# A change to a kernel

A Trainium2 kernel in raw Bass. Each change is traced through the code before it is run; then its result is given, and at the end why.

## The inputs

From the reference program:

~~~python
D_MODEL = 2048
BATCH = 1
SEQ = 256
DEPTH = 1
GLA_HEADS = 4
GLA_DK = 256
GLA_DV = 512
GLA_GATE_RANK = 16
GLA_GATE_TEMP = 16.0
GLA_CHUNK = 64
DSA_HEADS = 16
DSA_HEAD_DIM = 128
IDX_HEADS = 16
IDX_DIM = 64
DSA_TOPK = 256
DSA_QBLOCK = 128
MEM_LEN = 256
XATTN_HEADS = 4
XATTN_HEAD_DIM = D_MODEL // XATTN_HEADS
PEER_HEADS = 8
PEER_NKEYS = 128
PEER_NEXPERTS = PEER_NKEYS * PEER_NKEYS
PEER_KEY_DIM = 256
PEER_HALF = PEER_KEY_DIM // 2
PEER_TOPK = 16
PEER_BLOCK = 64
ROPE_THETA = 10000.0
RMS_EPS = 1e-6
IN_WIDTHS = (
    GLA_HEADS * GLA_DK,
    GLA_HEADS * GLA_DK,
    GLA_HEADS * GLA_DV,
    GLA_HEADS * GLA_DV,
    GLA_GATE_RANK,
    DSA_HEADS * DSA_HEAD_DIM,
    DSA_HEAD_DIM,
    DSA_HEAD_DIM,
    IDX_HEADS * IDX_DIM,
    IDX_DIM,
    IDX_HEADS,
    D_MODEL,
    D_MODEL,
)
IN_DIM = sum(IN_WIDTHS)
kernel_name = "hybrid_gla_dsa_peer_block"
_drawn_inputs = setup_inputs
def setup_inputs(seed: int = 0) -> dict:
    key = jax.random.key(seed)
    ks = jax.random.split(key, 24)
    f32 = jnp.float32
    D = D_MODEL
    L = DEPTH
    def nrm(k, shape, scale):
        return jax.random.normal(k, shape, f32) * scale
    def gain(k, shape):
        return 1.0 + 0.02 * jax.random.normal(k, shape, f32)
    return {
        "x": nrm(ks[0], (BATCH, SEQ, D), 1.0),
        "mem": nrm(ks[1], (BATCH, MEM_LEN, D), 1.0),
        "positions": jnp.broadcast_to(jnp.arange(SEQ, dtype=jnp.int32), (BATCH, SEQ)),
        "norm_mix_g": gain(ks[2], (L, D)),
        "w_in": nrm(ks[3], (L, D, IN_DIM), D ** -0.5),
        "gla_gate_w2": nrm(ks[4], (L, GLA_GATE_RANK, GLA_HEADS * GLA_DK), GLA_GATE_RANK ** -0.5),
        "gla_gate_b": nrm(ks[5], (L, GLA_HEADS * GLA_DK), 0.1),
        "gla_head_norm_g": gain(ks[6], (L, GLA_HEADS, GLA_DV)),
        "w_proj_gla": nrm(ks[7], (L, GLA_HEADS * GLA_DV, D), (GLA_HEADS * GLA_DV) ** -0.5),
        "w_proj_dsa": nrm(ks[8], (L, DSA_HEADS * DSA_HEAD_DIM, D), (DSA_HEADS * DSA_HEAD_DIM) ** -0.5),
        "w_out": nrm(ks[9], (L, D, D), D ** -0.5),
        "norm_x_g": gain(ks[10], (L, D)),
        "norm_mem_g": gain(ks[11], (L, D)),
        "w_xq": nrm(ks[12], (L, D, XATTN_HEADS * XATTN_HEAD_DIM), D ** -0.5),
        "w_xk": nrm(ks[13], (L, D, XATTN_HEADS * XATTN_HEAD_DIM), D ** -0.5),
        "w_xv": nrm(ks[14], (L, D, XATTN_HEADS * XATTN_HEAD_DIM), D ** -0.5),
        "w_xo": nrm(ks[15], (L, XATTN_HEADS * XATTN_HEAD_DIM, D), (XATTN_HEADS * XATTN_HEAD_DIM) ** -0.5),
        "norm_ffn_g": gain(ks[16], (L, D)),
        "peer_wq": nrm(ks[17], (L, D, PEER_HEADS * PEER_KEY_DIM), D ** -0.5),
        "peer_sub_keys": nrm(ks[18], (L, PEER_HEADS, 2, PEER_NKEYS, PEER_HALF), PEER_HALF ** -0.5),
        "peer_u": nrm(ks[19], (L, PEER_NEXPERTS, D), D ** -0.5),
        "peer_v": nrm(ks[20], (L, PEER_NEXPERTS, D), 0.5),
        "norm_final_g": gain(ks[21], (D,)),
    }
def setup_inputs(seed=0):
    import zlib
    import numpy as np
    out = dict(_drawn_inputs(seed))
    spreads = {}
    factors = {'gla_head_norm_g': 2.787,
     'norm_x_g': 4.819,
     'norm_mem_g': 3.886,
     'norm_final_g': 7.622,
     'norm_ffn_g': 5.867}
    for name, (base, spread) in spreads.items():
        noise = np.random.default_rng([zlib.crc32(name.encode()), seed]).standard_normal(out[name].shape)
        drawn = base * np.exp(spread * noise) if base else spread * noise
        out[name] = jnp.asarray(drawn.astype(out[name].dtype))
    for name, factor in factors.items():
        out[name] = (out[name] * factor).astype(out[name].dtype)
    return out
~~~

## The kernel

This version passes the check below. Parts that the changes do not touch are left out, as marked.

~~~python
from contextlib import ExitStack, contextmanager
import numpy as np
import concourse.bass as bass
from concourse import mybir
F32 = mybir.dt.float32
F32R = mybir.dt.float32r
I32 = mybir.dt.int32
U32 = mybir.dt.uint32
ALU = mybir.AluOpType
ACT = mybir.ActivationFunctionType
AX = mybir.AxisListType
P = 128
T = 256
TT = T // P
D = 2048
KT = D // P
# ... lines 17 to 20 left out
GLA_H, DK, DV, RANK = 4, 256, 512, 16
# ... lines 22 to 24 left out
XH, XD = 4, D // 4
PEER_H, NKEYS, PTOP = 8, 128, 16
GROUPS = TT * PEER_H
RING = 8
BATCH = 4
VCOLS = D // 2
# ... lines 31 to 39 stand in the diff
                  ("d_q", DSA_H * DH), ("d_k", DH), ("d_v", DH), ("i_q", IDX_H * IDX_D), ("i_k", IDX_D), ("i_w", IDX_H),
                  ("gate_a", D), ("gate_b", D)):
    COL[_name] = _at
    _at += _w
IN_DIM = _at
# ... lines 45 to 57 left out
C_IDENT = 0
C_MASK = P
C_COLS = C_MASK + P * len(LEVELS)
C_IOTA = C_COLS + 8
C_END = C_IOTA + NKEYS
# ... lines 63 to 86 left out
class Chain:
    def __init__(self, eng, sem, apart):
        self.eng, self.sem, self.apart, self.base, self.n = eng, sem, apart, 0, 0
    def __call__(self, *steps):
        for ins in steps:
            ins.then_inc(self.sem, 1)
            self.n += 1
        self.apart(self.sem, self.base + self.n)
    @contextmanager
    def loop(self, lo, hi, per):
        start = self.base + self.n
        with self.eng.Fori(lo, hi) as i:
            self.base, self.n = i * per + (start - lo * per), 0
            yield i
            assert self.n == per, f"the body has {self.n} chained steps, not {per}"
        self.base, self.n = start + (hi - lo) * per, 0
class Apart:
    def __init__(self, eng, met):
        self.eng, self.met, self.value = eng, met, eng.alloc_register("wait_value")
    def __call__(self, sem, value):
        if isinstance(value, int):
            wait(self.eng, sem, value)
        else:
            self.eng.reg_mov(self.value, value)
            self.eng.wait_ge(self.met, 1)
            self.eng.wait_ge(sem, self.value)
def wait(eng, sem, value):
    if not isinstance(value, int) or value > 0:
        eng.wait_ge(sem, value)
def hybrid_block(nc, a):
    ctx = ExitStack()
    sems = {}
    def sem(name):
        if name not in sems:
            sems[name] = ctx.enter_context(nc.semaphore(name))
        return sems[name]
    base = (nc.sbuf_base + 63) // 64 * 64
    K = 1024
    def sb(name, shape, at, dt=F32):
        return nc.alloc_sbuf_tensor_at("b_" + name, [P] + list(shape), dt, offset=base + int(at))[:]
    RAW, HI, LO, ACTV, ATTN, HT, SCR, MRG, WRK, SML = (0, 32 * K, 48 * K, 64 * K, 96 * K, 128 * K, 144 * K, 160 * K,
# ... lines 128 to 144 left out
    ROWS = DH + IDX_H + RANK
# ... lines 146 to 181 left out
    skN = sb("skN", [2 * PEER_H, P], MRG)
    skT = sb("skT", [2 * PEER_H, P], MRG + 8 * K)
    qp = sb("qp", [2, 2, T], MRG)
    sims = sb("sims", [GROUPS, 2, NKEYS], SCR)
    R = MRG + 4 * K
    sc = sb("sc", [2, NKEYS], R)
    sc2 = sb("sc2", [2, NKEYS], R + K)
    cand = sb("cand", [PTOP, PTOP], R + 2 * K)
    cand2 = sb("cand2", [PTOP, PTOP], R + 3 * K)
    u_ring = sb("u_ring", [RING, D], ACTV)
    u_first = sb("u_first", [RING // 2, D], RAW)
# ... lines 193 to 200 stand in the diff
    v_hi = sb("v_hi", [2, VCOLS], SCR, F32R)
    v_lo = sb("v_lo", [2, VCOLS], SCR + 8 * K, F32R)
    gfin = sb("gfin", [D], HT)
    consts = sb("consts", [C_END], SML)
    s1 = SML + 4 * ((C_END + 7) // 8 * 8)
# ... lines 206 to 214 left out
    isel_all = sb("isel_all", [2, GROUPS * PTOP], s1 + 4 * K + 384)
    w_all = sb("w_all", [GROUPS * PTOP], s1 + 6 * K + 384)
    turned = sb("turned", [3, T], SML + 4 * C_MASK)
# ... lines 218 to 223 left out
    tif = sb("tif", [2, PTOP], s0 + 256)
    cv = sb("cv", [PTOP], s0 + 384)
    ci = sb("ci", [PTOP], s0 + 448, U32)
    cpart = sb("cpart", [2, PTOP], s0 + 512, U32)
    cpartf = sb("cpartf", [2, PTOP], s0 + 640)
    s2 = s1 + 8 * K + 384
    negmax = sb("negmax", [8], s2)
    psums = sb("psums", [8], s2 + 32)
    prec = sb("prec", [8], s2 + 64)
    gsum = sb("gsum", [8], s2 + 96)
    stat = sb("stat", [8], s2 + 128)
# ... lines 235 to 241 stand in the diff
    ident = consts[:, C_IDENT:C_IDENT + P]
    def const(n):
        return consts[:, n:n + 1]
    def mask(n):
        return consts[:, C_MASK + n * P:C_MASK + (n + 1) * P]
    bank = [nc.alloc_psum_tensor(f"bank{n}", [P, 512], F32)[:] for n in range(8)]
# ... lines 248 to 257 left out
    def load_pair(sp, apart, p, sources):
        for c, (w, col) in enumerate(sources):
            rows = w.rearrange("(q k p) n -> q p k n", q=UQ, p=P)
            for q in range(UQ):
                apart(w_split, unit(p, c, q) - 2 * UQ + 1)
                sp.dma_start(raw[:, UQ * c + q], rows[q][:, :, bass.ds(col, CH)]).then_inc(w_landed[UQ * c + q], 16)
    def split_high(act, p, c):
        for q in range(UQ):
            act.wait_ge(w_landed[UQ * c + q], p * 16 + 16)
            wait(act, units_used, unit(p, c, q) - UQ + 1)
            act.activation(w_hi[:, q], raw[:, UQ * c + q], ACT.Copy).then_inc(w_high, 1)
# ... lines 269 to 272 left out
    def multiply(pe, p, c, hi, lo, tokens_out=False, operand=None):
        wait(pe, bank_free[c], p)
        for q in range(UQ):
# ... lines 276 to 278 left out
            for n in range(2):
                for k in range(UK):
                    kt = UK * q + k
                    for t, (x, w) in enumerate(((hi, w_hi), (lo, w_hi), (hi, w_lo))):
# ... lines 283 to 286 left out
                        mm = pe.matmul(proj[c][:, n], lhs, rhs, start=(q == 0 and n == 0 and k == 0 and t == 0),
# ... lines 288 to 305 left out
    def squares(eng, tag, src, quarters, on_activation=True):
# ... lines 307 to 321 left out
    def norm_root(act, tag):
        act.wait_ge(sem("norm_sums"), nth(NORMS, tag) + 1)
        act.activation(rstd, bank[6][:, 0:T], ACT.Sqrt, scale=1.0 / D, bias=const(EPSC)).then_inc(sem("norm_root"), 1)
    def norm_scale(dve, link, tag, src, row, quarters=range(4)):
        for q in quarters:
# ... lines 327 to 329 left out
            for k in range(4 * q, 4 * q + 4):
                ins = dve.scalar_tensor_tensor(out=scr[:, k], in0=src[:, k], scalar=gains[:, row + k:row + k + 1], in1=rstd,
                                               op0=ALU.mult, op1=ALU.mult)
            ins.then_inc(sem("normed"), 1)
    def normed(eng, tag, quarters=4):
        eng.wait_ge(sem("normed"), nth(NORMS, tag, 4) + quarters)
    def operand_high(act, tag, src, hi):
        for q in range(4):
            if tag in NORMS:
                normed(act, tag, q + 1)
            act.activation(hi[:, 4 * q:4 * q + 4], src[:, 4 * q:4 * q + 4], ACT.Copy).then_inc(sem("operand_high"), 1)
# ... lines 341 to 343 left out
    def operand_low(eng, tag, src, hi, lo, pool=False, quarters=range(4)):
# ... lines 345 to 355 left out
    TURNED = ("x", "mem")
    def turn_in(pe, tag, src, steps=range(8)):
        before = nth(TURNED, tag, 8)
        for j in steps:
            wait(pe, sem("copied_in"), before + j - 3 if j > 3 else 0)
            for k in range(2):
                for t in range(TT):
                    mm = pe.transpose(bank[2 + j % 4][:, k * T + t * P:k * T + (t + 1) * P],
                                      src[:, t, (2 * j + k) * P:(2 * j + k + 1) * P], ident)
            mm.then_inc(sem("turned_in"), 1)
    def copy_in(act, tag, dst, steps=range(8)):
        before = nth(TURNED, tag, 8)
        for j in steps:
            act.wait_ge(sem("turned_in"), before + j + 1)
            act.activation(dst[:, 2 * j:2 * j + 2], bank[2 + j % 4].rearrange("p (k t) -> p k t", k=2),
# ... lines 371 to 376 stand in the diff
        else:
            with eng.Fori(lo, hi) as i:
                body(i)
    FIRST_DQ, LAST_DQ = 2 * DQ, 2 * GB - 1
    def chunk_in(s, lo, hi):
        return not isinstance(s, int) or lo <= s <= hi
    u_landed = [sem(f"u_landed{s}") for s in range(RING)]
# ... lines 384 to 389 left out
    def _(sp):
        apart = Apart(sp, w_split)
# ... lines 392 to 401 left out
        def stream(first, lo, hi, w, col=0):
# ... lines 403 to 415 left out
        for first, name in ((XK, "w_xk"), (WO, "w_out"), (XV, "w_xv"), (XQ, "w_xq"), (XO, "w_xo"), (PQ, "peer_wq")):
            stream(first, 0, 4, square(name))
        sp.wait_ge(sem("dotted"), PEER_H * PTOP)
        sp.wait_ge(sem("seeded"), 1)
        v_rows = a["peer_v"][0]
        def load_values(b, first=False):
            for n in range(4 * BATCH):
                if not (first and n < 4):
                    apart(sem("v_split"), b * 4 * BATCH + (n - 3))
                rows = v_rows[bass.ds(b * 2 * BATCH * P + n // 2 * P, P)]
                sp.dma_start(v_raw[n % 4], rows[:, n % 2 * VCOLS:(n % 2 + 1) * VCOLS]).then_inc(v_landed[n % 4], 16)
        load_values(0, first=True)
        with sp.Fori(1, NKEYS // (2 * BATCH)) as b:
            load_values(b)
        sp.wait_ge(sem("v_split"), 2 * NKEYS - 2)
# ... lines 431 to 438 left out
    def _(pool):
        apart = Apart(pool, sem("keep_ready"))
# ... lines 441 to 455 left out
        pool.wait_ge(sem("cross_scored"), XH)
        pool.dma_start(skN, a["peer_sub_keys"][0].rearrange("h s n d -> n (h s) d")).then_inc(sem("keys_landed"), 16)
        operand_low(pool, "h3", scr, att_hi, att_lo, pool=True)
        normed(pool, "h3")
        pool.wait_ge(sem("h_rows"), 8)
# ... lines 461 to 467 stand in the diff
            pool.tensor_copy(stage_idx[:, slot], idx_all[:, bass.ds(g * PTOP, PTOP)]).then_inc(sem("idx_staged"), 1)
            apart(sem("idx_staged"), g + 1)
            for k in range(PTOP):
                if early and k == 0:
                    pool.wait_ge(units_used, unit(PQ, 0))
                if early and k == RING // 2:
                    pool.wait_ge(w_split, unit(END, 0))
                if early and k == RING + RING // 2:
                    pool.wait_ge(units_used, unit(END, 0))
                if not early or k >= RING:
                    apart(sem("dotted"), g * PTOP + (k - RING + 1))
# ... lines 479 to 529 stand in the diff
            w = spread[:, :, b * BATCH:(b + 1) * BATCH].rearrange("p a i t -> p i a t")
            hi, lo = (x[:, slot].rearrange("p i (a t) -> p i a t", a=TT) for x in (e_hi, e_lo))
# ... lines 532 to 538 stand in the diff
        pool.wait_ge(sem("first_split"), 1)
        pool.wait_ge(sem("e_split"), first - 1)
        pool.wait_ge(sem("idx_staged"), GROUPS)
        for phase in range(4):
            steps = sorted([(8 * j, "batch", first + 6 * phase + j + 1) for j in range(6)] +
                           [(3 * k - 5, "row", k) for k in range(PTOP)])
            for _, what, k in steps:
                if what == "batch":
                    split_weights(k, k % 2)
                else:
                    n = phase * PTOP + k
                    wait(pool, sem("late_used"), n - 1)
# ... lines 551 to 556 left out
    def _(act):
        act.dma_start(consts, a["consts"]).then_inc(sem("consts_landed"), 16)
        for dst, src in ((gain_rows[G_MIX:G_X], a["norm_mix_g"][0].rearrange("(k p) -> k p", p=P)),
# ... lines 560 to 565 left out
            act.dma_start(dst, src).then_inc(sem("gains_landed"), 16)
# ... lines 567 to 570 left out
        act.activation(gains, bank[7][:, 0:G_ROWS], ACT.Copy).then_inc(sem("gains_ready"), 1)
# ... lines 572 to 574 left out
        for n, tab in enumerate((sin_d, cos_d, sin_i, cos_i)):
            act.wait_ge(sem("angles"), n + 1)
            act.activation(tab, tab, ACT.Sin).then_inc(sem("tables"), 1)
        def swap_halves(src, w, done):
            for s in range(0, P, w):
                o = s ^ w
                ins = act.activation(swap[s:s + w, 0:src.shape[1]], src[o:o + w], ACT.Copy)
            ins.then_inc(done, 1)
        act.wait_ge(sem("small_done"), 3)
        operand_ready(act, "x")
        swap_halves(bank[2][:, 0:T].unsqueeze(1), IDX_D // 2, sem("small_swapped"))
# ... lines 586 to 597 left out
        def dsa_exp(j, par):
            for hh in range(2):
                n = 2 * par + hh
                act.wait_ge(sem("dsa_max"), j * 2 + hh + 1)
                for t, (lo, hi) in enumerate(((0, 1), (1, 3))):
                    ins = act.activation(probs[:, n, lo:hi], probs[:, n, lo:hi], ACT.Exp,
                                         bias=negmax[:, 2 * n + t:2 * n + t + 1], accum_out=psums[:, 2 * n + t:2 * n + t + 1])
# ... lines 605 to 644 left out
        def gate_step(first, gate_evac=sigmoid_gate):
# ... lines 646 to 656 left out
        act.activation(ge, ge, ACT.Exp, scale=-1.0).then_inc(sem("gate_exp"), 1)
        act.wait_ge(sem("gate_exp"), 1)
        act.activation(ge, ge, ACT.Ln, bias=1.0).then_inc(sem("gate_ln"), 1)
# ... lines 660 to 756 left out
        def cross_high(h):
            act.wait_ge(sem("cross_out"), h + 1)
            for n in range(2):
                ins = act.activation(act_hi[:, 4 * h + 2 * n:4 * h + 2 * n + 2], bank[6 + n].rearrange("p (e t) -> p e t", e=2),
# ... lines 761 to 782 left out
        for j in range(8):
            act.wait_ge(sem("rows_turned"), j + 1)
            act.activation(hN[:, j // 4, (j % 4) * 512:(j % 4 + 1) * 512], bank[2 + j % 4], ACT.Copy).then_inc(sem("h_rows"), 1)
# ... lines 786 to 798 left out
        act.activation(stat[:, 0:2], gsum[:, 0:2], ACT.Sqrt, scale=1.0 / D, bias=const(EPSC)).then_inc(sem("row_root"), 1)
        def peer_pair(p, i, last=False):
            def evac(p, c):
                multiplied(act, p, c)
                wait(act, sem("peer_scored"), i * 2 - 2 + c + 1)
                act.activation(qp[:, c], proj[c], ACT.Copy).then_inc(bank_free[c], 1)
# ... lines 805 to 810 left out
            for c in range(2):
                act.wait_ge(sem("peer_scored"), i * 2 + c + 1)
                view = bank[2 + c].rearrange("p (s t n) -> p s t n", s=2, t=TT)
                for t in range(TT):
                    dst = sims[:, bass.ds(i * 2 + (t * PEER_H + c), 1)].rearrange("p g s n -> p (g s) n")
                    ins = act.activation(dst, view[:, :, t], ACT.Copy)
                ins.then_inc(sem("sims_ready"), 1)
        act.wait_ge(sem("keys_ready"), 4)
# ... lines 819 to 834 stand in the diff
            act.activation(gelu, dots, ACT.Gelu_apprx_tanh).then_inc(sem("gelu_ready"), 1)
        def values_high(at, steps, first=False):
            for n in steps:
                act.wait_ge(v_landed[n % 4], at * 16 + (n // 4 + 1) * 16)
                if not (first and n < 2):
                    act.wait_ge(sem("v_high_used"), at * 4 + (n - 1))
                act.activation(v_hi[:, n % 2], v_raw[n % 4], ACT.Copy).then_inc(sem("v_high"), 1)
        peer_pair(PQ, 0)
        peer_pair(PQ + 1, 1)
        gate_exp(0)
        peer_pair(PQ + 2, 2)
        gate_exp(1)
        peer_pair(PQ + 3, 3, last=True)
        expert_gelu(0)
        gate_exp(2)
        gate_exp(3)
# ... lines 851 to 871 stand in the diff
        values_high(4, range(16))
        for phase in range(4):
            with act.Fori(0, 4) as i:
                values_high(i * 3 + (LATE_UNIT // 4 + 12 * phase), range(12))
            if phase % 2 == 0:
                act.wait_ge(sem("late_dots"), 2 * phase + 4)
                act.activation(gelu, dots, ACT.Gelu_apprx_tanh).then_inc(sem("gelu_ready"), 1)
        with act.Fori(14, 16) as b:
            values_high(b * 4, range(16))
        for n in (0, 1, 4, 5, 2, 3, 6):
            act.wait_ge(sem("v_used"), 2 * NKEYS - 1 + n % 4 // 2)
            ins = act.activation(hN[:, n // 4, n % 4 * 512:(n % 4 + 1) * 512], bank[n], ACT.Square, accum_out=gsum[:, n:n + 1])
        ins.then_inc(sem("out_squares"), 1)
        act.wait_ge(sem("out_summed"), 1)
        act.activation(stat[:, 6:8], stat[:, 6:8], ACT.Sqrt, scale=1.0 / D, bias=const(EPSC)).then_inc(sem("out_root"), 1)
    @block.tensor
    def _(pe):
        pe.wait_ge(sem("consts_landed"), 16)
# ... lines 890 to 893 left out
        pe.transpose(bank[7][:, 0:G_ROWS], gain_rows[0:G_ROWS], ident[0:G_ROWS, 0:G_ROWS]).then_inc(sem("gains_turned"), 1)
# ... lines 895 to 899 left out
        def small(out, lhs, rhs):
            for k in range(KT):
                normed(pe, "x", k // 4 + 1)
                mm = pe.matmul(out, lhs(k), rhs(k), start=(k == 0), stop=(k == KT - 1))
# ... lines 904 to 906 left out
        for t in range(TT):
            mm = small(bank[4][:, t * ROWS:(t + 1) * ROWS], lambda k: scr[:, k, t * P:(t + 1) * P],
                       lambda k: small_w[:, k, 2 * P:])
        mm.then_inc(sem("small_done"), 1)
        operand_ready(pe, "x")
        def index_scores(s):
            if s == 0:
                pe.wait_ge(sem("small_roped"), 2)
                pe.wait_ge(sem("small_copied"), 1)
                for t in range(TT):
                    mm = pe.transpose(bank[7][0:RANK, t * P:(t + 1) * P], low_rows[:, t], ident)
# ... lines 918 to 1044 left out
        def run(first, lo, hi, hi_op, lo_op, tokens_out=False):
# ... lines 1046 to 1058 left out
        def cross_logits(h):
            pe.wait_ge(bank_free[1], XQ + h + 1)
            for t in range(TT):
                for k in range(4):
                    mm = pe.matmul(bank[2 + h % 2][:, t * T:(t + 1) * T], qx[:, h % 2, k, t * P:(t + 1) * P], kcT[:, 4 * h + k],
                                   start=(k == 0), stop=(k == 3))
            mm.then_inc(sem("cross_scored"), 1)
        def cross_turn(h):
            pe.wait_ge(sem("cross_probs"), h + 1)
            for m in range(2):
                for t in range(TT):
                    mm = pe.transpose(bank[4 + h % 2][:, m * T + t * P:m * T + (t + 1) * P], px[:, h % 2, t, m * P:(m + 1) * P],
                                      ident)
            mm.then_inc(sem("cross_turned"), 1)
        def cross_values(h):
            pe.wait_ge(sem("cross_probsT"), h + 1)
            wait(pe, sem("cross_operand"), h)
            for e in range(4):
                for m in range(2):
                    o = h * XD + e * P
                    mm = pe.matmul(bank[6 + e // 2][:, (e % 2) * T:(e % 2 + 1) * T], vcN[:, m, o:o + P], pxT[:, h % 2, m],
# ... lines 1080 to 1099 left out
        def turn_rows(steps):
            for j in steps:
# ... lines 1102 to 1104 left out
                for k in range(4):
                    mm = pe.transpose(bank[2 + j % 4][:, k * P:(k + 1) * P], hT[:, (j % 4) * 4 + k, t * P:(t + 1) * P], ident)
                mm.then_inc(sem("rows_turned"), 1)
        turn_rows(range(8))
        norm_sum(pe, "h3")
        for g in range(2 * PEER_H):
            if g % 4 == 0:
                pe.wait_ge(sem("h_rows"), 5 + g // 4)
            mm = pe.transpose(bank[2 + g // 4][:, (g % 4) * P:(g % 4 + 1) * P], skN[:, g], ident)
            if g % 4 == 3:
                mm.then_inc(sem("keys_turned"), 1)
        def peer_pair(i):
# ... lines 1117 to 1120 left out
            for c in range(2):
                pe.wait_ge(bank_free[c], i + PQ + 1)
                wait(pe, sem("sims_ready"), i * 2 + c - 1)
                for s in range(2):
                    for t in range(TT):
                        o = (s * TT + t) * NKEYS
                        mm = pe.matmul(bank[2 + c][:, o:o + NKEYS], qp[:, c, s, t * P:(t + 1) * P],
                                       skT[:, bass.ds(i * 4 + 2 * c + s, 1)].rearrange("p g n -> p (g n)"), start=True, stop=True)
                mm.then_inc(sem("peer_scored"), 1)
# ... lines 1130 to 1158 stand in the diff
                               skip_group_check=True)
            return mm
        def values(b, first=False, last=False):
            for n in range(4 * BATCH):
                if first and n == 0:
                    pe.wait_ge(sem("first_split"), 1)
                elif n % (2 * BATCH) == 0:
                    pe.wait_ge(sem("e_split"), b * 2 + n // (2 * BATCH))
                pe.wait_ge(sem("v_split"), b * 4 * BATCH + n + 1)
                slot, i, v = n // (2 * BATCH), n // 2 % BATCH, n % 2
                for parts, x, done in (((e_hi, e_lo), v_hi, "v_high_used"), ((e_hi,), v_lo, "v_used")):
                    for t in range(TT):
                        for e in parts:
                            for m in range(2):
                                mm = pe.matmul(bank[4 * t + 2 * v + m], e[:, slot, i, t * P:(t + 1) * P],
                                               x[:, v, m * 512:(m + 1) * 512], start=False,
                                               stop=(last and n >= 4 * BATCH - 2 and x is v_lo), skip_group_check=True)
# ... lines 1176 to 1191 stand in the diff
            values(b)
        pe.wait_ge(sem("late_used"), 4 * PTOP)
        for n in range(4):
            pe.matmul(bank[4 + n], ident, late_sum[:, n * 512:(n + 1) * 512], start=False, stop=False, skip_group_check=True)
        values(NKEYS // (2 * BATCH) - 1, last=True)
    @block.vector
    def _(dve):
        link = Chain(dve, sem("vector_step"), Apart(dve, sem("ones_ready")))
# ... lines 1200 to 1220 left out
        dve.wait_ge(sem("tables"), 4)
        for tab, sgn in ((sin_d, SGN_D), (sin_i, SGN_I)):
            link(dve.tensor_scalar(tab, tab, const(sgn), None, ALU.mult))
        def rope(src, n, cos_t, sin_t, out, done, bank_done=None):
            wide = [P, n, T]
            ins = dve.tensor_tensor(rot[:, 0:n], src, cos_t.unsqueeze(1).broadcast_to(wide), ALU.mult)
            if bank_done is not None:
                ins.then_inc(bank_done, 1)
# ... lines 1229 to 1231 left out
        rope(bank[2][:, 0:T].unsqueeze(1), 1, cos_i, sin_i, kiT.unsqueeze(1), sem("small_roped"))
        dve.wait_ge(sem("small_swapped"), 2)
        rope(bank[3][:, 0:T].unsqueeze(1), 1, cos_d, sin_d, kdT.unsqueeze(1), sem("small_roped"))
        def index_add(s):
            if s == 0:
                dve.wait_ge(sem("small_copied"), 1)
            for h in range(4 * s, 4 * s + 4):
                dve.wait_ge(sem("idx_relued"), h + 1)
                wait(dve, sem("idx_added"), h)
                for t, (lo, hi) in enumerate(((0, P), (P, 3 * P))):
                    w = idx_w[:, t, h:h + 1]
                    if h == 0:
                        ins = dve.tensor_scalar(score[:, lo:hi], relu[:, 0, lo:hi], w, None, ALU.mult)
                    else:
                        ins = dve.scalar_tensor_tensor(out=score[:, lo:hi], in0=relu[:, h % 2, lo:hi], scalar=w,
# ... lines 1247 to 1431 left out
        def run(first, lo, hi, evac=None):
# ... lines 1433 to 1504 left out
        def route(g):
            at = bass.ds(g * PTOP, PTOP)
            link(dve.tensor_copy(sc, sims[:, bass.ds(g, 1)].rearrange("p g s n -> p (g s) n")))
            top16(*[(tv[:, s], ti[:, s], sc[:, s], sc2[:, s]) for s in range(2)])
            wait(dve, sem("gate_exped"), g)
# ... lines 1510 to 1522 left out
            dve.scalar_tensor_tensor(out=idx_all[:, at], in0=isel_all[:, 0, at], scalar=float(NKEYS), in1=isel_all[:, 1, at],
                                     op0=ALU.mult, op1=ALU.add).then_inc(sem("routed"), 1)
            dve.wait_ge(sem("gate_exped"), g + 1)
            link(dve.reciprocal(stat[:, 5:6], stat[:, 5:6]))
            link(dve.tensor_scalar(gates_all[:, at], egate, stat[:, 5:6], None, ALU.mult))
        def dot_rows(g, t):
            for k in range(PTOP):
                dve.wait_ge(u_landed[k % RING], g * 32 + (k // RING + 1) * 16)
                u = row_tile(k, first=isinstance(g, int) and g == 0)
                dve.tensor_tensor_reduce(u, u, xnN[:, t], 1.0, 0.0, ALU.mult, ALU.add, dots[:, k:k + 1]
                                         ).then_inc(sem("dotted"), 1)
        def weigh(g):
# ... lines 1535 to 1554 stand in the diff
                if not (first and n < 2):
                    dve.wait_ge(sem("v_used"), at * 4 + (n - 1))
                dve.tensor_tensor(v_lo[:, n % 2], v_raw[n % 4], v_hi[:, n % 2].bitcast(F32), ALU.subtract
                                  ).then_inc(sem("v_split"), 1)
        def late_rows(g, phase):
            with dve.Fori(0, 4) as i:
                for k in range(4):
                    at = i * 3 + (LATE_UNIT // 4 + 12 * phase)
                    values_low(at, (3 * k,))
                    dve.wait_ge(sem(f"late_landed{k % 2}"), i * 32 + (phase * 128 + k // 2 * 16 + 16))
                    row = late_row[k % 2]
# ... lines 1566 to 1568 left out
                    else:
                        dve.wait_ge(sem("late_used"), i * 4 + (phase * PTOP + k))
# ... lines 1571 to 1573 left out
                    if phase % 2 == 0 and k == 3:
                        dve.wait_ge(sem("late_used"), i * 4 + (phase * PTOP + 4))
                        dve.tensor_copy(dots[:, bass.ds(i * 4, 4)], late_dots).then_inc(sem("late_dots"), 1)
# ... lines 1577 to 1590 left out
        dve.wait_ge(sem("sims_ready"), PEER_H)
# ... lines 1592 to 1596 left out
            route(g + 3)
            weigh(g)
        with link.loop(8, EARLY - 1, ROUTE_PER) as g:
            dot_rows(g, 1)
            route(g + 3)
# ... lines 1602 to 1611 stand in the diff
        dve.tensor_tensor(lo, spread[:, :, 0:BATCH].rearrange("p a i t -> p i a t"), hi.bitcast(F32), ALU.subtract
                          ).then_inc(sem("first_split"), 1)
        values_low(0, range(2, 16), first=True)
        values_low(4, range(16))
        for n, g in enumerate(LATE):
# ... lines 1617 to 1621 left out
            dve.wait_ge(sem("weights_ready"), g + 1)
# ... lines 1623 to 1625 left out
        dve.wait_ge(sem("v_used"), 2 * NKEYS)
# ... lines 1627 to 1657 left out
~~~

## The check

Each version is built for the chip and then run in the instruction-level simulator with its race detector on. The run must end, and the outputs must be finite and agree with the reference within bounds. A version can fail by a data race, a semaphore race, a deadlock, NaN or inf, wrong values, a read of memory that it has not written, or a refusal by the build. The simulator fills memory that was never written with NaN and refuses most reads of bytes that still belong to an earlier tile. The race detector takes semaphore waits and drains, with what follows from them, as order. Queue order serves between TensorE's matmuls and transposes, except in the row-tile case below; on another engine it does not order a compute instruction's write after an earlier compute instruction's read, whatever the distance. It also counts as data races, when nothing orders them, two engines on one PSUM bank and 32-partition quadrant, reads included; two matmuls from different row tiles of one tiling mode into one bank and quadrant; and two Pool instructions in which different Q7 cores both read or both write the same 16 partitions, the cores being counted from each operand's start partition. A wait on an engine's compute instruction covers its earlier compute instructions. Most reads of SBUF or PSUM bytes last written under another tensor's name are refused, padding included.

## Change 1, to the kernel above

~~~diff
--- before.py
+++ after.py
@@ -31,9 +31,11 @@
 LATE = (GROUPS - 2, GROUPS - 1)
 EARLY = LATE[0]
 LATE_UNIT = 32
-ALONE = 6
-PLACES = 8
-SPREAD = 16
+UNIT = 4
+UNITS = T // UNIT
+KEPT = 8
+COLS = 6
+ROWS_HELD = 2
 COL = {}
 _at = 0
 for _name, _w in (("g_q", GLA_H * DK), ("g_k", GLA_H * DK), ("g_v", GLA_H * DV), ("g_r", GLA_H * DV), ("g_low", RANK),
@@ -193,8 +195,9 @@
     spread = sb("spread", [TT, NKEYS, P], RAW)
     late_row = [sb(f"late_row{n}", [D], RAW + n * 64 * K) for n in range(2)]
     late_sum = sb("late_sum", [D], RAW + 8 * K)
-    row_hot = sb("row_hot", [RING, NKEYS], MRG)
-    col_hot = sb("col_hot", [SPREAD, NKEYS], MRG + 8 * K)
+    row_hot = sb("row_hot", [ROWS_HELD, UNIT, NKEYS], MRG)
+    col_ring = sb("col_ring", [COLS, UNIT, NKEYS], MRG + 4 * K)
+    col_kept = sb("col_kept", [KEPT, UNIT, NKEYS], SCR)
     e_hi = sb("e_hi", [2, BATCH, T], MRG, F32R)
     e_lo = sb("e_lo", [2, BATCH, T], MRG + 8 * K, F32R)
     v_raw = [sb(f"v_raw{n}", [VCOLS], (HT if n < 2 else WRK + 4 * K) + n % 2 * 4 * K + n // 2 * 4 * K) for n in range(4)]
@@ -235,7 +238,6 @@
     egate = sb("egate", [PTOP], s2 + 160)
     dots = sb("dots", [PTOP], s2 + 224)
     gelu = sb("gelu", [PTOP], s2 + 288)
-    stage_place = sb("stage_place", [3, SPREAD], s2 + 672)
     late_dots = sb("late_dots", [4], s2 + 864)
     stage_idx = sb("stage_idx", [4, PTOP], s2 + 416, U32)
     assert base + s2 + 880 <= nc.sbuf_usable_end
@@ -371,6 +373,17 @@
                            ACT.Copy).then_inc(sem("copied_in"), 1)
     def row_tile(k, first=False):
         return u_first[:, k - RING // 2] if first and RING // 2 <= k < RING else u_ring[:, k % RING]
+    def col_at(u):
+        first = UNITS // 2
+        if u < first:
+            return col_ring[:, 2 + u % (COLS - 2)]
+        return col_kept[:, u - first] if u < first + KEPT else col_ring[:, (u - first - KEPT) % COLS]
+    def cols_of(maker):
+        rest = range(UNITS // 2 + KEPT, UNITS)
+        pool = [u for u in rest if (u - UNITS // 2) % 4 != 3]
+        if maker == "pool":
+            return pool
+        return [u for u in range(UNITS) if u not in pool]
     def over(eng, lo, hi, body):
         if hi - lo == 1:
             body(lo)
@@ -461,7 +474,7 @@
         for t in range(TT):
             pool.dma_start(xnN[:, t], a["norm_ffn_g"][0].partition_broadcast(P)).then_inc(sem("ffn_gain_landed"), 16)
         u_rows = a["peer_u"][0]
-        def gather_rows(g, slot, early=False, chunk=None):
+        def gather_rows(g, slot, early=False):
             pool.wait_ge(sem("routed"), g + 1)
             if not early:
                 apart(sem("dotted"), g * PTOP + (1 - RING))
@@ -479,51 +492,27 @@
                 pool.indirect_dma_start(row_tile(k, early), None, u_rows,
                                         bass.IndirectOffsetOnAxis(ap=stage_idx[:, slot, k:k + 1], axis=0)
                                         ).then_inc(u_landed[k % RING], 16)
-                if chunk is not None and k % 4 == 3:
-                    if k > PTOP // 2:
-                        mark_places(chunk + 1, (chunk + 1) * SPREAD, part=k // 4 - 2)
-                    elif not isinstance(g, int) or g > PEER_H:
-                        mark_places(chunk, chunk * SPREAD, part=k // 4 + 2)
-        def mark_places(c, before, count=SPREAD, part=None):
-            if not part:
-                if isinstance(c, int) and c % PEER_H == 0:
-                    pool.wait_ge(sem("tables_turned"), c // PEER_H + 1)
-                apart(sem("places_marked"), before)
-                apart(sem("rows_marked"), before if count == SPREAD else ALONE * SPREAD)
-                pool.tensor_copy(stage_place, turned[:, :, bass.ds(c * SPREAD, SPREAD)]).then_inc(sem("place_staged"), 1)
-                apart(sem("place_staged"), c + 1)
-            for k in range(count) if part is None else range(4 * part, 4 * part + 4):
-                if not isinstance(c, int) or c > 0:
-                    apart(sem("token_spread"), c * SPREAD + (k + 1 - SPREAD))
-                pool.tensor_scalar(col_hot[:, k], consts[:, C_IOTA:], stage_place[:, 1, k:k + 1], None, ALU.is_equal
-                                   ).then_inc(sem("places_marked"), 1)
-                if count == SPREAD:
-                    if not isinstance(c, int) or c > 0 or k >= RING:
-                        apart(sem("token_spread"), c * SPREAD + (k + 1 - RING))
-                    pool.tensor_scalar(row_hot[:, k % RING], consts[:, C_IOTA:], stage_place[:, 0, k:k + 1],
-                                       stage_place[:, 2, k:k + 1], ALU.is_equal, ALU.mult).then_inc(sem("rows_marked"), 1)
+        def pool_cols():
+            pool.wait_ge(sem("tables_turned"), 2)
+            for u in cols_of("pool"):
+                pool.wait_ge(sem("unit_spread"), max(UNITS // 2, u - COLS + 1))
+                for k in range(UNIT):
+                    at = UNIT * u + k
+                    ins = pool.tensor_scalar(col_at(u)[:, k], consts[:, C_IOTA:], turned[:, 1, at:at + 1], None, ALU.is_equal)
+                ins.then_inc(sem("cols_by_pool"), 1)
         gather_rows(0, 0, early=True)
         pool.wait_ge(sem("sims_ready"), PEER_H)
         gather_rows(1, 1)
         with pool.Fori(1, 4) as i:
             for s in range(2):
                 gather_rows(i * 2 + s, s)
-        gather_rows(8, 0, chunk=-1)
-        gather_rows(9, 1, chunk=0)
-        with pool.Fori(0, 2) as i:
-            for n in range(2):
-                gather_rows(i * 2 + (10 + n), n, chunk=i * 2 + (1 + n))
-        for part in (2, 3):
-            mark_places(ALONE - 1, (ALONE - 1) * SPREAD, part=part)
-        def marked(c):
-            return c * PLACES + ALONE * (SPREAD - PLACES)
+        with pool.Fori(4, EARLY // 2) as i:
+            for s in range(2):
+                gather_rows(i * 2 + s, s)
         pool.wait_ge(sem("routed"), GROUPS)
         for n, g in enumerate(LATE):
             pool.tensor_copy(stage_idx[:, 2 + n], idx_all[:, g * PTOP:(g + 1) * PTOP]).then_inc(sem("idx_staged"), 1)
-        for c in range(ALONE, PEER_H + 1):
-            mark_places(c, marked(c), PLACES)
-        with pool.Fori(PEER_H + 1, GROUPS) as c:
-            mark_places(c, marked(c), PLACES)
+        pool_cols()
         def split_weights(b, slot):
             if b > 1:
                 apart(sem("v_used"), (b - 1) * 2 * BATCH)
@@ -532,7 +521,7 @@
             pool.tensor_copy(hi, w).then_inc(sem("e_high"), 1)
             apart(sem("e_high"), b)
             pool.tensor_tensor(lo, w, hi.bitcast(F32), ALU.subtract).then_inc(sem("e_split"), 1)
-        pool.wait_ge(sem("spread_copied"), T // 4)
+        pool.wait_ge(sem("spread_copied"), UNITS)
         first = LATE_UNIT // (2 * BATCH)
         for b in range(1, first + 1):
             split_weights(b, b % 2)
@@ -819,16 +808,39 @@
         def gate_exp(g):
             act.wait_ge(sem("cands_ready"), g + 1)
             act.activation(egate, cv, ACT.Exp, bias=stat[:, 4:5], accum_out=stat[:, 5:6]).then_inc(sem("gate_exped"), 1)
-        def spread_out(c, t):
-            for m in range(SPREAD // 4):
-                act.wait_ge(sem("token_spread"), c * SPREAD + 4 * m + 4)
-                act.activation(spread[:, t, :, bass.ds(c * SPREAD + (4 * m - t * P), 4)].rearrange("p i t -> p t i"),
-                               bank[m % 2].rearrange("p (t i) -> p t i", t=4),
-                               ACT.Copy).then_inc(sem("spread_copied"), 1)
-        def turned_tables(t):
-            act.wait_ge(sem("tables_in_bank"), t + 1)
-            act.activation(turned[:, :, t * P:(t + 1) * P], bank[0][:, 0:3 * P].rearrange("p (n t) -> p n t", n=3), ACT.Copy
+        def copy_unit(u):
+            act.wait_ge(sem("unit_spread"), u + 1)
+            t, at = divmod(UNIT * u, P)
+            act.activation(spread[:, t, :, at:at + UNIT].rearrange("p i t -> p t i"),
+                           bank[u % 2].rearrange("p (t i) -> p t i", t=UNIT), ACT.Copy).then_inc(sem("spread_copied"), 1)
+        apart_hot = Chain(act, sem("hot_step"), Apart(act, sem("consts_landed")))
+        def distance(out, table, u):
+            for k in range(UNIT):
+                at = UNIT * u + k
+                ins = act.activation(out[:, k], consts[:, C_IOTA:], ACT.Abs, scale=-1.0, bias=turned[:, table, at:at + 1])
+            return ins
+        def make_cols(u):
+            apart_hot(distance(col_at(u), 1, u))
+            act.activation(col_at(u), col_at(u), ACT.Relu, scale=-1.0, bias=1.0).then_inc(sem("cols_by_act"), 1)
+        def make_unit(u):
+            row = row_hot[:, u % ROWS_HELD]
+            wait(act, sem("unit_spread"), u - ROWS_HELD + 1)
+            apart_hot(distance(row, 0, u), distance(col_at(u), 1, u))
+            act.activation(col_at(u), col_at(u), ACT.Relu, scale=-1.0, bias=1.0).then_inc(sem("cols_by_act"), 1)
+            apart_hot(act.activation(row, row, ACT.Relu, scale=-1.0, bias=1.0))
+            for k in range(UNIT):
+                at = UNIT * u + k
+                ins = act.activation(row[:, k], row[:, k], ACT.Copy, scale=turned[:, 2, at:at + 1])
+            ins.then_inc(sem("rows_by_act"), 1)
+            if u > 0:
+                copy_unit(u - 1)
+        def turn_over(n, tables):
+            act.wait_ge(sem("tables_in_bank"), n + 1)
+            lo, hi = tables
+            at = slice(0, P) if n == 0 else slice(P, T)
+            act.activation(turned[:, lo:hi, at], bank[0][:, 0:(hi - lo) * P].rearrange("p (n t) -> p n t", n=hi - lo), ACT.Copy
                            ).then_inc(sem("tables_turned"), 1)
+            act.wait_ge(sem("tables_turned"), n + 1)
         def expert_gelu(g):
             act.wait_ge(sem("dotted"), g * PTOP + PTOP)
             wait(act, sem("weights_ready"), g)
@@ -851,21 +863,30 @@
         with act.Fori(1, 8) as g:
             expert_gelu(g)
             gate_exp(g + 3)
-        turned_tables(0)
-        with act.Fori(8, EARLY - 1) as g:
-            expert_gelu(g)
-            gate_exp(g + 3)
-            spread_out(g - 8, 0)
+        turn_over(0, (0, 3))
+        made = 0
+        for g in range(7, EARLY - 1):
+            if g > 7:
+                expert_gelu(g)
+                gate_exp(g + 3)
+            for u in range(made, min(made + (4 if g == 7 else 6), UNITS // 2)):
+                make_unit(u)
+                made = u + 1
+        copy_unit(UNITS // 2 - 1)
+        turn_over(1, (0, 2))
+        act.wait_ge(sem("routed"), GROUPS)
+        for u in range(UNITS // 2, UNITS // 2 + KEPT):
+            make_cols(u)
         expert_gelu(EARLY - 1)
-        spread_out(EARLY - 1 - 8, 0)
-        for c in range(ALONE, PEER_H):
-            spread_out(c, 0)
-        turned_tables(1)
-        with act.Fori(8, GROUPS - 1) as c:
-            spread_out(c, 1)
+        turn_over(2, (2, 3))
+        mine = [u for u in cols_of("act") if u >= UNITS // 2 + KEPT]
+        for u in range(UNITS // 2, UNITS):
+            ahead = u + COLS - 2
+            if ahead in mine:
+                act.wait_ge(sem("unit_spread"), max(UNITS // 2, ahead - COLS + 1))
+                make_cols(ahead)
+            copy_unit(u)
         values_high(0, range(2), first=True)
-        spread_out(GROUPS - 1, 1)
-        act.wait_ge(sem("spread_copied"), T // 4)
         act.activation(e_hi[:, 0].rearrange("p i (a t) -> p i a t", a=TT),
                        spread[:, :, 0:BATCH].rearrange("p a i t -> p i a t"), ACT.Copy).then_inc(sem("first_high"), 1)
         values_high(0, range(2, 16), first=True)
@@ -1130,29 +1151,28 @@
         peer_pair(0)
         with pe.Fori(1, 4) as i:
             peer_pair(i)
-        def turn_tables(t):
-            pe.wait_ge(sem("weights_ready"), min((t + 1) * PEER_H, EARLY))
-            wait(pe, sem("spread_copied"), t * P // 4)
-            for n, src in enumerate((isel_all[:, 0], isel_all[:, 1], w_all)):
-                mm = pe.transpose(bank[0][:, n * P:(n + 1) * P], src[:, t * P:(t + 1) * P], ident)
+        def turn_tables(n, tables, t, copied):
+            wait(pe, sem("spread_copied"), copied)
+            for k, src in enumerate(tables):
+                mm = pe.transpose(bank[0][:, k * P:(k + 1) * P], src[:, t * P:(t + 1) * P], ident)
             mm.then_inc(sem("tables_in_bank"), 1)
-            pe.wait_ge(sem("tables_turned"), t + 1)
-        def spread_weights(c, first=False, shared=False):
-            for k in range(SPREAD):
-                if k % 4 == 0 and not (first and k < 8):
-                    pe.wait_ge(sem("spread_copied"), c * (SPREAD // 4) + (k // 4 - 1))
-                if not shared:
-                    pe.wait_ge(sem("places_marked"), c * SPREAD + k + 1)
-                elif k < PLACES:
-                    pe.wait_ge(sem("places_marked"), c * PLACES + (ALONE * (SPREAD - PLACES) + k + 1))
-                elif k % 4 == 0:
-                    pe.wait_ge(sem("more_places"), c * ((SPREAD - PLACES) // 4) + ((k - PLACES) // 4 + 1 - ALONE * (SPREAD - PLACES) // 4))
-                if shared:
-                    pe.wait_ge(sem("rows_ready"), c * SPREAD + (k + 1 - ALONE * SPREAD))
-                else:
-                    pe.wait_ge(sem("rows_marked"), c * SPREAD + k + 1)
-                pe.matmul(bank[k // 4 % 2][:, k % 4 * P:(k % 4 + 1) * P], col_hot[:, k], row_hot[:, k % RING], start=True,
-                          stop=True).then_inc(sem("token_spread"), 1)
+            pe.wait_ge(sem("tables_turned"), n + 1)
+        def spread_unit(u):
+            by_act, by_pool = cols_of("act"), cols_of("pool")
+            if u >= 2:
+                pe.wait_ge(sem("spread_copied"), u - 1)
+            if u in by_act:
+                pe.wait_ge(sem("cols_by_act"), by_act.index(u) + 1)
+            else:
+                pe.wait_ge(sem("cols_by_pool"), by_pool.index(u) + 1)
+            if u < UNITS // 2:
+                pe.wait_ge(sem("rows_by_act"), u + 1)
+            else:
+                pe.wait_ge(sem("rows_by_vector"), u + 1 - UNITS // 2)
+            for k in range(UNIT):
+                mm = pe.matmul(bank[u % 2][:, k * P:(k + 1) * P], col_at(u)[:, k], row_hot[:, u % ROWS_HELD, k], start=True,
+                               stop=True)
+            mm.then_inc(sem("unit_spread"), 1)
         def seed(banks):
             for n in banks:
                 mm = pe.matmul(bank[n], ident, hN[:, n // 4, n % 4 * 512:(n % 4 + 1) * 512], start=True, stop=False,
@@ -1176,16 +1196,17 @@
                     mm.then_inc(sem(done), 1)
         pe.wait_ge(sem("sims_ready"), PEER_H)
         seed(range(2, 8)).then_inc(sem("seeded"), 1)
-        turn_tables(0)
-        spread_weights(0, first=True)
-        with pe.Fori(1, ALONE) as c:
-            spread_weights(c)
-        with pe.Fori(ALONE, PEER_H) as c:
-            spread_weights(c, shared=True)
-        turn_tables(1)
-        with pe.Fori(8, GROUPS) as c:
-            spread_weights(c, shared=True)
-        pe.wait_ge(sem("spread_copied"), T // 4)
+        pe.wait_ge(sem("weights_ready"), PEER_H)
+        turn_tables(0, (isel_all[:, 0], isel_all[:, 1], w_all), 0, 0)
+        for u in range(UNITS // 2):
+            spread_unit(u)
+        pe.wait_ge(sem("routed"), GROUPS)
+        turn_tables(1, (isel_all[:, 0], isel_all[:, 1]), 1, UNITS // 2)
+        pe.wait_ge(sem("weights_ready"), EARLY)
+        turn_tables(2, (w_all,), 1, UNITS // 2)
+        for u in range(UNITS // 2, UNITS):
+            spread_unit(u)
+        pe.wait_ge(sem("spread_copied"), UNITS)
         seed(range(2))
         values(0, first=True)
         with pe.Fori(1, NKEYS // (2 * BATCH) - 1) as b:
@@ -1535,20 +1556,13 @@
             at = bass.ds(g * PTOP, PTOP)
             dve.wait_ge(sem("gelu_ready"), g + 1)
             dve.tensor_tensor(w_all[:, at], gelu, gates_all[:, at], ALU.mult).then_inc(sem("weights_ready"), 1)
-        def mark_rows(c):
-            if isinstance(c, int):
-                dve.wait_ge(sem("tables_turned"), c // PEER_H + 1)
-            for k in range(SPREAD):
-                if k == PLACES:
-                    dve.wait_ge(sem("token_spread"), c * SPREAD)
-                    for j in range(PLACES, SPREAD, 4):
-                        dve.tensor_tensor(col_hot[:, j:j + 4], consts[:, C_IOTA:].unsqueeze(1).broadcast_to([P, 4, NKEYS]),
-                                          turned[:, 1, bass.ds(c * SPREAD + j, 4)].unsqueeze(2).broadcast_to([P, 4, NKEYS]),
-                                          ALU.is_equal).then_inc(sem("more_places"), 1)
-                dve.wait_ge(sem("token_spread"), c * SPREAD + (k + 1 - RING))
-                token = bass.ds(c * SPREAD + k, 1)
-                dve.tensor_scalar(row_hot[:, k % RING], consts[:, C_IOTA:], turned[:, 0, token], turned[:, 2, token],
-                                  ALU.is_equal, ALU.mult).then_inc(sem("rows_ready"), 1)
+        def mark_rows(u):
+            dve.wait_ge(sem("unit_spread"), max(UNITS // 2, u - ROWS_HELD + 1))
+            for k in range(UNIT):
+                at = UNIT * u + k
+                ins = dve.tensor_scalar(row_hot[:, u % ROWS_HELD, k], consts[:, C_IOTA:], turned[:, 0, at:at + 1],
+                                        turned[:, 2, at:at + 1], ALU.is_equal, ALU.mult)
+            ins.then_inc(sem("rows_by_vector"), 1)
         def values_low(at, steps, first=False):
             for n in steps:
                 dve.wait_ge(sem("v_high"), at * 4 + n + 1)
@@ -1602,10 +1616,9 @@
             weigh(g)
         dot_rows(EARLY - 1, 1)
         weigh(EARLY - 1)
-        for c in range(ALONE, PEER_H + 1):
-            mark_rows(c)
-        with dve.Fori(9, GROUPS) as c:
-            mark_rows(c)
+        dve.wait_ge(sem("tables_turned"), 3)
+        for u in range(UNITS // 2, UNITS):
+            mark_rows(u)
         values_low(0, range(2), first=True)
         dve.wait_ge(sem("first_high"), 1)
         hi, lo = (x[:, 0].rearrange("p i (a t) -> p i a t", a=TT) for x in (e_hi, e_lo))
~~~

### Trace

1. The diff, in order.
   - Constants: ALONE, PLACES and SPREAD go; UNIT=4, UNITS=64, KEPT=8, COLS=6 and ROWS_HELD=2 come.
   - Buffers: `row_hot` becomes [2,4,128] at MRG, `col_ring` is [6,4,128] at MRG+4K, and `col_kept` is [8,4,128] at SCR. `stage_place` goes. `col_at` and `cols_of` are helpers.
   - Pool: the marking inside the gathers goes; `pool_cols` is added, with semaphore `cols_by_pool`.
   - ACT: `copy_unit`, `make_cols`, `make_unit` and `turn_over`; semaphores `hot_step`, `cols_by_act`, `rows_by_act`, `unit_spread`; a new schedule.
   - PE: `turn_tables` in three parts, and `spread_unit` into banks 0 and 1.
   - DVE: `mark_rows(u)` with `rows_by_vector`.

2. Buffer overlap. One unit of hot rows is 4·128·4 = 2 KiB.
   - `row_hot` covers MRG..+4K, which is `qp`. Col slots 0 and 1 cover +4K..+8K, which is `sc`, `sc2`, `cand` and `cand2`. Slots 2..5 cover +8K..+16K, which is `skT`. `col_kept` covers SCR..+16K, which is `sims` and later `v_hi`/`v_lo`.
   - Is `qp` or `skT` still read when unit 0 is made? `turn_over(0)` waits for `tables_in_bank` ≥ 1, a PE increment after every `peer_pair`; closed.
   - Is `cand` still in use when slots 0 and 1 are written? The first half uses only `2 + u % 4`. Unit 40 (slot 0) is made by Pool after `pool.wait_ge(sem("routed"), GROUPS)`.
   - Is `sims` still read? ACT waits for `routed` 16 before `make_cols(32)`, and `routed` follows the `sc` copy of each route; closed.

3. First half, ACT and PE.
   - u=0: the distances go into row 0 and col slot 2. `apart_hot` waits on `hot_step`, the Relu of the col raises `cols_by_act` to 1, the Relu of the row is waited for, and the scaling Copy raises `rows_by_act` to 1.
   - u=2: `unit_spread` ≥ 1, so unit 0 has left row slot 0.
   - u=20: `unit_spread` ≥ 19. Col slot 2 was last read by unit 16.
   - PE unit u needs `spread_copied` ≥ u-1, that is `copy_unit(u-2)`, issued at the end of `make_unit(u-1)`. No cycle.
   - Counts over g=7..12: 4, 10, 16, 22, 28, 32. `copy_unit(31)` follows.
   - Does ACT block DVE? At g=7 PE needs `weights_ready` 8, from `weigh(7)`, which needs `gelu_ready` 8. `expert_gelu(7)` lies in the preceding Fori; closed.

4. Values and operands. |turned - iota| is 0 or at least 1 for integers, so relu(1 - d) is exactly 1 or 0, and the Copy scales by the weight. The Trainium skill lists abs, relu and copy as present in every table set, and allows [128,1] pointer operands for scale and bias. `bias=1.0` already occurs in the `Ln` line.

5. Table turns. Turn 1 waits for `spread_copied` 32, so bank 0 is drained before the transposes. ACT writes `turned[:, 0:2, 128:256]`, and PE waits for `tables_turned` 2. Turn 2 waits for `weights_ready` 14; ACT issues `expert_gelu(13)` before `turn_over(2)`, so `weigh(13)` can run. What `w_all` holds for groups 14 and 15 is set in left-out lines. The read of it occurs after the same `weights_ready` 14 as before.

6. Second half.
   - Pool's list is 40, 41, 42, 44, 45, 46, … 62: eighteen units. ACT's is 43, 47, 51, 55, 59, 63.
   - Pool u=46, slot 0: it waits for `unit_spread` ≥ 41, so unit 40 is done.
   - ACT at u=39: ahead 43, waits for 38. At u=59: ahead 63, slot 5, waits for 58, so unit 57 is done.
   - PE indices: unit 43 is `by_act` index 40 and needs 41, and ACT has made 40 before it. Unit 63 needs 46.
   - DVE u=32 waits for 32; u=34 waits for 33; u=63 waits for 62, so row slot 1 of unit 61 is free. `rows_by_vector` ends at 32.
   - `copy_unit(32)` starts writing `spread[:, 1]`, at RAW+64K, over `u_ring`. `expert_gelu(13)` waited for `dotted` 224, so the rows are finished.

7. Pool gathers. `Fori(4, 7)` gives g=8..13, alternating slots 0 and 1. The `idx_staged` count is 14 + 2 = 16, matching the later wait for GROUPS. The former waits on `token_spread` guarded only the removed writes of `row_hot` and `col_hot`.

8. End of ACT's spread. The old lines were `spread_out(GROUPS - 1, 1)`, then `act.wait_ge(sem("spread_copied"), T // 4)`, then the `e_hi[:, 0]` activation. The new ones are `copy_unit(63)`, `values_high(0, range(2), first=True)`, then the same activation. The wait goes.
   - The activation reads `spread[:, :, 0:BATCH]`: all 256 tokens of keys 0..3. `copy_unit(63)` writes tokens 124..127 of t=1, every key; `copy_unit(62)` writes 120..123.
   - Question: does another wait order those two writes before the read? ACT's last relevant wait is `unit_spread` ≥ 64 in `copy_unit(63)`. PE's unit 63 had waited for `spread_copied` ≥ 62, so copies 0..61 are covered, while 62 and 63 are not.
   - `values_high` with `first` and n of 0 and 1 waits only on `v_landed[0]` and `v_landed[1]` ≥ 16. SP issues those loads after `dotted` 128 and `seeded`, with no tie to `spread_copied`. The `v_high_used` wait is skipped for n < 2.
   - Thus the two copies and the read stand on one ACT queue with two activations between them and no semaphore.

9. Does queue order serve? Between compute instructions the check gives queue order only to TensorE, and takes waits and drains as order elsewhere. The Trainium skill's Vector page says that a same-engine read after write is not made safe by the pipeline flush; it measured a ScalarE accumulator output read stale as the next op's scale, and notes that an intervening DVE op hid such staleness. Two activations lie between here, so values may well come out right in practice, but that is distance and not an order. ACT code such as `act.wait_ge(sem("gate_exp"), 1)` after its own Exp carries the order explicitly. The suspicion stays open and becomes the finding.

10. Consumers after that. `first_high` covers the earlier copies for DVE. Pool waits for `spread_copied` 64, and so does PE before seeding banks 0 and 1. `e_hi[:, 0]` overlies `row_hot`, whose last PE read is covered by `unit_spread` 64. `v_hi` over `col_kept` is covered likewise.

11. Weighing. No deadlock, space or value fault appears. One unordered pair is present on every schedule: the writes of `copy_unit(62)` and `copy_unit(63)` against ACT's read of `spread` for `e_hi`. The forecast is a data race, with the reservation that a detector may accept a read two ScalarE instructions behind its write.

Verdict before the run: it fails with a data race (chance of passing: 23 in 100).

### Result

The version failed with a data race.

~~~text
RaceCondition: Single-core race (core 0)
READ(b_spread_116) without proper synchronization with prior op WRITE(b_spread_116) which is Activation instruction #1471, but this READ is only synchronized with Activation instructions through #1470.
Prior Instruction I-5643 : ACT Activation wait:S[unit_spread]>=63 out=[dt.float32@b_spread_116_set+16504:[[32768, 128], [1, 4], [128, 128]]] in=[dt.float32@bank0_set:[[512, 128], [1, 512]], 0, 1, 0] func=ActivationFunctionType.Copy  update:S[spread_copied]++1
Current Instruction I-5650 : ACT Activation out=[dt.float32r@b_e_hi_123_set:[[2048, 128], [1, 1024]]] in=[dt.float32@b_spread_116_set:[[32768, 128], [128, 4], [16384, 2], [1, 128]], 0, 1, 0] func=ActivationFunctionType.Copy  update:S[first_high]++1
~~~

## Trying a fix

Steps 8 and 9 found this. `I-5643`, which waits for `unit_spread` ≥ 63, is `copy_unit(62)`, Activation instruction #1471. `I-5650` is the `e_hi[:, 0]` read, ordered only through #1470. ACT needs `spread_copied` at `UNITS` before it; that also covers `copy_unit(63)`.

~~~diff
--- before.py
+++ after.py
@@ -888,4 +888,5 @@
             copy_unit(u)
         values_high(0, range(2), first=True)
+        act.wait_ge(sem("spread_copied"), UNITS)
         act.activation(e_hi[:, 0].rearrange("p i (a t) -> p i a t", a=TT),
                        spread[:, :, 0:BATCH].rearrange("p a i t -> p i a t"), ACT.Copy).then_inc(sem("first_high"), 1)
~~~

The 64 copies each raise `spread_copied` once, so the wait for 64 covers every write of `spread` before the read. All 64 stand earlier on the ACT queue and PE finishes unit 63 without anything from after the wait, so no deadlock arises. `e_hi[:, 0]` over `row_hot` is safe through `unit_spread` 64. The remaining risk is a second fault that this race hid in the value phase, which looks unlikely. Chance of passing: 87 in 100.

The patched version passed the check.

The run confirms that the restored wait removes the race and that the rest passes in the simulator; the patched version was not run on a chip. It cures the fault, since the read needs all 64 copies. It keeps the two activations of `values_high` ahead of the wait, giving up only a start of the `e_hi` read before the last copies finish. A wait directly after the loop would also serve, but would hold those two back.

## Why change 1 failed

The deciding rule is the check's: waits and drains are order, and between compute instructions of one engine queue order serves only for TensorE's matmuls and transposes, except in the row-tile case. Before the change, `act.wait_ge(sem("spread_copied"), T // 4)` stood just before the `e_hi[:, 0]` activation and covered all 64 copies.

On a chip the case is unclear. The Trainium skill's VectorE page says that a same-engine read after write needs a semaphore, and it measured stale reads between consecutive ops, but one intervening Vector op removed the staleness. Here three activations follow copy 62 and two follow copy 63.

The trace in hindsight. The forecast was right, by the real cause. Step 8 decided it, with the removed wait and the bound of copies 0..61.
Steps 8, 9 and 11 are wrong on one count: the two activations between write and read hold for `copy_unit(63)` only. After `copy_unit(62)`, the write reported, three come first: copy 63 and two from `values_high`.
These counts of steps 6 and 8 hold on a recount: 18 Pool units, 46 for `by_act`, 32 for `rows_by_vector`, 224 for `dotted`, and 62 copies covered.
Step 11's reservation about the detector is settled: it did not accept this distance. Step 5 left the `w_all` contents of the late groups to unprinted lines.

To carry over. When a rewrite of one engine's schedule drops a wait on that engine's own semaphore, work out which of its last writes the remaining cross-engine waits still cover. With two buffers in rotation, as here, the final two copies were left uncovered.
